# A change to a kernel

A Trainium2 kernel in raw Bass. Each change is traced through the code before it is run; then its result is given, and at the end why.

## The inputs

From the reference program:

~~~python
D_MODEL = 2048
BATCH = 1
SEQ = 256
DEPTH = 1
CHUNK = 64
D_MIX = D_MODEL
D_LRU = D_MIX // 2
D_POOL = D_MIX - D_LRU
LRU_HEADS = 16
LRU_HEAD_DIM = D_LRU // LRU_HEADS
CONV_WIDTH = 4
LRU_C = 8.0
POOL_WINDOWS = (2, 4, 8, 16)
POOL_GROUPS = len(POOL_WINDOWS)
POOL_GROUP_DIM = D_POOL // POOL_GROUPS
D_FF = ((8 * D_MODEL + 3 * 256 - 1) // (3 * 256)) * 256
N_MOD = 6
EPS = 1e-6
RET_HEADS = 4
RET_HEAD_DIM = 256
RET_WIDTH = RET_HEADS * RET_HEAD_DIM
RET_CHUNK = 128
RET_ROPE_THETA = 10000.0
MOBA_HEADS = 8
MOBA_HEAD_DIM = 128
MOBA_WIDTH = MOBA_HEADS * MOBA_HEAD_DIM
MOBA_BLOCK = 256
MOBA_TOPK = 3
MOBA_Q_CHUNK = 64
ROPE_THETA = 500000.0
ROT_DIM = MOBA_HEAD_DIM // 4
D_FF_2 = 5632
CONV_WIDTH_2 = 3
IN_SIZES = (RET_WIDTH, RET_WIDTH, RET_WIDTH, RET_WIDTH,
            MOBA_WIDTH, MOBA_WIDTH, MOBA_WIDTH,
            D_MODEL, D_MODEL)
IN_TOTAL = sum(IN_SIZES)
_drawn_inputs = setup_inputs
def setup_inputs(seed=0):
    out = dict(first_inputs(seed))
    for name, value in second_inputs(seed + 1).items():
        if name != "x":
            out[name + "_2"] = value
    return out
def setup_inputs(seed=0):
    import zlib
    import numpy as np
    out = dict(_drawn_inputs(seed))
    spreads = {}
    factors = {'g_norm_mix': 3.073,
     'b_conv': 3.804,
     'b_rg_a': 8.0,
     'b_rg_i': 8.0,
     'g_norm_ffn': 3.075,
     'ret_norm_w_2': 3.356,
     'conv_b_2': 8.0}
    for name, (base, spread) in spreads.items():
        noise = np.random.default_rng([zlib.crc32(name.encode()), seed]).standard_normal(out[name].shape)
        drawn = base * np.exp(spread * noise) if base else spread * noise
        out[name] = __import__('jax').numpy.asarray(drawn.astype(out[name].dtype))
    for name, factor in factors.items():
        out[name] = (out[name] * factor).astype(out[name].dtype)
    return out
~~~

## The kernel

This version passes the check below. Parts that the changes do not touch are left out, as marked.

~~~python
from contextlib import ExitStack
import concourse.bass as bass
import concourse.mybir as mybir
import numpy as np
F32 = mybir.dt.float32
F32R = mybir.dt.float32r
ACT = mybir.ActivationFunctionType
ALU = mybir.AluOpType
AX = mybir.AxisListType
P = 128
T = 256
D = 2048
DB = D // P
SLAB = 256
CHUNKS = 4
KT = DB // CHUNKS
RAW = 8
RING = 4
EPS = 1e-6
D_LRU = D // 2
LRU_HEAD = 64
LB = D_LRU // P
# ... lines 23 to 27 left out
N_MOD = 6
# ... lines 29 to 34 left out
IN_SLABS = (2 * D_LRU + D_LRU) // SLAB
OUT_SLABS = D // SLAB
# ... lines 37 to 71 stand in the diff
PARAMS = {}
_at = 0
for _name, _rows in (
    ("c", DB), ("b_ada", N_MOD * DB), ("g_norm_mix", DB), ("w_conv", CONV * LB), ("b_conv", LB), ("b_rg_a", LB),
# ... lines 76 to 79 left out
    PARAMS[_name] = (_at, _rows)
    _at += _rows
N_PARAMS = _at
class Steps:
    def __init__(self):
        self.base, self.done = 0, 0
# ... lines 86 to 90 left out
        self.base, self.done = self.outer + i * per, 0
    def leave(self, turns):
        assert self.done == self.per, (self.done, self.per)
        self.base, self.done = self.outer + turns * self.per, 0
def build(nc, dram, out):
    ctx = ExitStack()
    def at(name, shape, offset, dt=F32):
        return nc.alloc_sbuf_tensor_at(name, shape, dt, offset=offset)
    top = 16512
    def place(size):
        nonlocal top
        where, top = top, top + size
        return where
    raw = at("raw", [P, RAW, KT, SLAB], place(RAW * KT * SLAB * 4))
    split = at("split", [P, RING, KT, 2, SLAB], place(RING * KT * 2 * SLAB * 4), F32R)
    H_AT = place(DB * 2 * T * 4)
    h_s = at("h_s", [P, DB, 2, T], H_AT, F32R)
    MID = place(DB * 2 * T * 4)
# ... lines 109 to 112 left out
    val4 = at("val4", [P, 4, T], val_at)
    par = at("par", [P, N_PARAMS], place(N_PARAMS * 4))
    mod = at("mod", [P, N_MOD * DB], place(N_MOD * DB * 4))
# ... lines 116 to 122 stand in the diff
    lam_p = at("lam_p", [P, LB], place(32))
    lam_8 = at("lam_8", [P, LB], place(32))
    lam_n8 = at("lam_n8", [P, LB], place(32))
# ... lines 126 to 130 left out
    SSQ = place(2048)
    ssq = at("ssq", [P, 2, T], SSQ)
    RSTD = place(1024)
    rstd = at("rstd", [P, T], RSTD)
    F = place(0)
    mid_s = at("mid_s", [P, DB, 2, T], MID, F32R)
# ... lines 137 to 140 left out
    gate_i = at("gate_i", [P, LB, T], MID + 24576)
    qk_r = at("qk_r", [P, RET_HEADS, 2, 2, T], MID)
    o_r = at("o_r", [P, LB, 2, T], MID, F32R)
# ... lines 144 to 152 stand in the diff
    lru_t = at("lru_t", [P, LB, T], F + 28672)
    xc = at("xc", [P, LB, T], F + 36960)
# ... lines 155 to 171 left out
    ssq_gf = at("ssq_gf", [P, 2, T], F + 20480)
    rstd_h = at("rstd_h", [P, T], F + 47360)
# ... lines 174 to 177 left out
    assert F + 49504 <= nc.sbuf_usable_end, (F + 49504, nc.sbuf_usable_end)
    def col(name, k=0, n=1):
        a = PARAMS[name][0] + k
# ... lines 181 to 186 stand in the diff
    hi_ready = sem("hi_ready")
    lo_ready = sem("lo_ready")
# ... lines 189 to 192 left out
    x_loaded = sem("x_loaded")
    side_loaded = sem("side_loaded")
# ... lines 195 to 208 stand in the diff
    ssq_added = sem("ssq_added")
    gf_squared = sem("gf_squared")
# ... lines 211 to 213 left out
    ssq_summed = sem("ssq_summed")
    var_ready = sem("var_ready")
    std_ready = sem("std_ready")
    norm_t = sem("norm_t")
    norm_hi = sem("norm_hi")
    h_ready = sem("h_ready")
# ... lines 220 to 224 left out
    gates_read = sem("gates_read")
# ... lines 226 to 267 left out
    S_IN = 0
    S_OUT = S_IN + IN_SLABS
    S_FFN = S_OUT + OUT_SLABS
# ... lines 271 to 277 left out
        S, pairs = first, 0
# ... lines 279 to 283 left out
        for first in (S_FFN, S_FFN2):
# ... lines 285 to 290 left out
    def _(sp):
        sp.dma_start(par[:, :], dram["params"]).then_inc(params_loaded, 16)
        def load(pair, c, src, kt=KT):
            if not (isinstance(pair, int) and pair == 0):
                sp.wait_ge(lo_ready, 2 * CHUNKS * pair + c - RAW + 1)
            sp.dma_start(raw[:, c, 0:kt, :].rearrange("p k n -> p (k n)"), src).then_inc(raw_loaded[c], 16)
# ... lines 297 to 320 stand in the diff
            elif S < S_FFN:
                src = dram["w_out"][S - S_OUT, c]
            else:
                src = (dram["w_ffn_gate"], dram["w_ffn_up"])[S % 2][(S - S_FFN) // 2, c]
# ... lines 325 to 346 left out
        for j in range(4):
            sp.wait_ge(out_ready, j + 1)
            sp.dma_start(out.rearrange("(b p) t -> p b t", p=P)[:, 4 * j:4 * j + 4, :], out_t[:, 4 * j:4 * j + 4, :])\
              .then_inc(stored, 16)
        sp.wait_ge(stored, 64)
# ... lines 352 to 357 stand in the diff
        pool.memset(pool_x[:, :, 0:WPAD], 0.0).then_inc(constants, 1)
        pool.memset(pool_a[:, :, 0:WPAD], 0.0).then_inc(constants, 1)
        for n in range(16):
# ... lines 361 to 367 stand in the diff
                    .then_inc(side_loaded, 16)
        pool.wait_ge(chunk_used, CHUNKS * S_FFN)
        pool.dma_start(rope_r[:, :, :], dram["rope_r"]).then_inc(tables_loaded, 16)
        pool.dma_start(rope_m[:, :, :], dram["rope_m"]).then_inc(tables_loaded, 16)
        pool.dma_start(decay[:, :, :], dram["decay"]).then_inc(tables_loaded, 16)
        pool.dma_start(cmask[:, :], dram["cmask"]).then_inc(tables_loaded, 16)
        pool.dma_start(perm[:, :], dram["perm"]).then_inc(tables_loaded, 16)
    @block.tensor
    def _(pe):
        def slab(S, s, acts, kt=KT, guard=None, tok=False, rides=False, after=None):
            if not (isinstance(S, int) and S < 2):
                pe.wait_ge(evacuated, evac_count_of(S) - 1)
            for c in range(CHUNKS):
                if guard is not None:
# ... lines 382 to 388 stand in the diff
            pe.wait_ge(lo_ready, G + 1)
            for k in range(kt):
                start, stop = first and k == 0, last and k == kt - 1
                for b in range(2):
                    if tok:
                        pe.matmul(ps[:, s, b, :], acts[:, k0 + k, 0, b * P:(b + 1) * P],
                                  split[:, slot, k, :, :].rearrange("p h n -> p (h n)"), start=start, stop=False)
                        mm = pe.matmul(ps[:, s, b, 0:SLAB], acts[:, k0 + k, 1, b * P:(b + 1) * P],
                                       split[:, slot, k, 0, :], start=False, stop=stop)
                    else:
                        pe.matmul(ps[:, s, b, :], split[:, slot, k, 0, b * P:(b + 1) * P],
                                  acts[:, k0 + k, :, :].rearrange("p h t -> p (h t)"), start=start, stop=False)
                        mm = pe.matmul(ps[:, s, b, 0:T], split[:, slot, k, 1, b * P:(b + 1) * P],
                                       acts[:, k0 + k, 0, :], start=False, stop=stop)
            mm.then_inc(chunk_used, 1)
# ... lines 404 to 463 stand in the diff
                pe.wait_ge(side_loaded, 16 * 5)
            if q >= 1:
                pe.wait_ge(gates_read, q)
            for b in range(2):
                blk = 2 * q + b
                pe.matmul(pm[b][:, 0:T], rg_a[:, blk, :], xc[:, blk, :], start=True, stop=True)
                mm = pe.matmul(pm[b][:, T:2 * T], rg_i[:, blk, :], xc[:, blk, :], start=True, stop=True)
# ... lines 471 to 481 stand in the diff
            slab(S_IN + q, q % 2, h_s, guard=normed(0) if q == 0 else None, rides=True)
# ... lines 483 to 491 left out
        def ffn(first, k_h, n_sq, h_s, mid_s, n_in=None):
# ... lines 493 to 609 left out
        ffn(S_FFN2, 3, 4, mid_s, h_s, n_in=3)
    @block.scalar
    def _(act):
        def convert(pair, s, c, kt=KT):
            G = 2 * CHUNKS * pair + CHUNKS * s + c
            act.wait_ge(raw_loaded[CHUNKS * s + c], 16 * (pair + 1))
            if not (isinstance(pair, int) and G < RING):
                act.wait_ge(chunk_used, G - RING + 1)
            act.activation(split[:, c, 0:kt, 0, :], raw[:, CHUNKS * s + c, 0:kt, :], ACT.Copy).then_inc(hi_ready, 1)
        def copy_low(E, s, used):
# ... lines 620 to 622 left out
            act.activation(low[:, s, :, :], ps[:, s, :, T:2 * T], ACT.Copy).then_inc(low_copied, 1)
        offset = [0]
        def turn(pair, s, mid=None, kt_next=KT):
# ... lines 626 to 632 left out
            S = 2 * pair + s
            copy_low(S + offset[0], s, CHUNKS * S + CHUNKS)
# ... lines 635 to 649 stand in the diff
                k_h, dst, gains = pre
                for b in range(2 * j, 2 * j + 2):
                    act.activation(dst[:, b, 0, :], x_t[:, b, :], ACT.Copy, scale=gains[:, b:b + 1]).then_inc(norm_hi, 1)
                if k_h == 2:
                    for b in range(2):
                        sq = act.activation(sq_gf[:, j % 2, b, :], x_t[:, 2 * j + b, :], ACT.Square,
                                            scale=col("g_norm_final", 2 * j + b))
                    sq.then_inc(gf_squared, 1)
            act.activation(val[:, j % 2, :, :], x_t[:, 2 * j:2 * j + 2, :], ACT.Square).then_inc(squared, 1)
        def root(n):
            act.wait_ge(var_ready, n + 1)
# ... lines 661 to 677 stand in the diff
                act.wait_ge(ssq_added, j - 1)
            act.activation(val[:, j % 2, :, :], x_t[:, 2 * j:2 * j + 2, :], ACT.Square).then_inc(squared, 1)
# ... lines 680 to 687 stand in the diff
                blk = 2 * q + b
                act.activation(gate_r[:, blk, :], pm[b][:, 0:T], ACT.Sigmoid, bias=col("b_rg_a", blk))
                last = act.activation(gate_i[:, blk, :], pm[b][:, T:2 * T], ACT.Sigmoid, bias=col("b_rg_i", blk))
            last.then_inc(gates_read, 1)
        def lru_decay(half):
            if half == 0:
                act.wait_ge(lam_ready, 1)
                act.wait_ge(gates_read, 4)
                act.wait_ge(conv_ready, 4)
            for blk in range(4 * half, 4 * half + 4):
                act.activation(lru_t[:, blk, :], gate_r[:, blk, :], ACT.Tanh, scale=lam_n8[:, blk:blk + 1])
            for blk in range(4 * half, 4 * half + 4):
                last = act.activation(gate_r[:, blk, :], gate_r[:, blk, :], ACT.Exp, scale=lam_8[:, blk:blk + 1])
# ... lines 701 to 707 stand in the diff
                    lru_decay(q - 5)
# ... lines 709 to 723 left out
        def y_high(j):
            act.wait_ge(y_full, j + 1)
            act.activation(mid_s[:, LB + 2 * j:LB + 2 * j + 2, 0, :], xc[:, 2 * j:2 * j + 2, :], ACT.Copy).then_inc(y_hi, 1)
        def pool_high(g):
            act.wait_ge(pool_mm, g + 1)
# ... lines 729 to 735 stand in the diff
            turn(q // 2, q % 2, mid=first_mid(q))
        gelu(3)
        y_high(3)
        for q in range(OUT_SLABS):
# ... lines 740 to 746 stand in the diff
        def ffn(first, n_sq, pre=None):
            for g, gu, n, down, kt, pairs in groups(first):
                def hidden_pair(i, kt_next=KT, mid=None):
                    pair = i + gu // 2
                    def up_mid(c):
                        if c == 0 and first == S_FFN:
                            act.wait_ge(evacuated, pair * 2 + 1)
                            act.activation(val[:, 0, :, :], val[:, 0, :, :], ACT.Silu).then_inc(act_done, 1)
                        elif c == 0:
                            act.wait_ge(val_ready, i + (pairs + 1))
                            act.activation(conv_o[:, 0, :, :], conv_o[:, 0, :, :], ACT.Silu).then_inc(act_done, 1)
                        if mid is not None:
                            mid(2 * i + 1, c)
                    turn(pair, 0, mid=mid and (lambda c: mid(2 * i, c)))
                    turn(pair, 1, mid=up_mid, kt_next=kt_next)
                done = 0
# ... lines 763 to 769 stand in the diff
                with act.Fori(done, n - 1) as i:
                    hidden_pair(i)
                hidden_pair(n - 1, kt)
# ... lines 773 to 863 left out
    def _(dve):
        steps = Steps()
        def own(ins):
            ins.then_inc(dve_step, 1)
            dve.wait_ge(dve_step, steps.next())
        def convert(pair, s, c, kt=KT):
            G = 2 * CHUNKS * pair + CHUNKS * s + c
            dve.wait_ge(hi_ready, G + 1)
            dve.tensor_tensor(split[:, c, 0:kt, 1, :], raw[:, CHUNKS * s + c, 0:kt, :],
                              split[:, c, 0:kt, 0, :].bitcast(F32), ALU.subtract).then_inc(lo_ready, 1)
        def evacuate(E, s, dst, scale=None):
# ... lines 875 to 885 left out
            ins.then_inc(evacuated, 1)
            dve.wait_ge(evacuated, E + 1)
        offset = [0]
        def turn(pair, s, dst, mid=None, kt_next=KT, scale=None):
            for c in range(CHUNKS):
                if s == 0:
                    convert(pair, 1, c, kt_next)
                else:
                    convert(pair + 1, 0, c, kt_next)
# ... lines 895 to 936 stand in the diff
                dve.tensor_copy(ssq[:, :, :], val[:, 0, :, :]).then_inc(ssq_added, 1)
            else:
                dve.wait_ge(ssq_added, OUT_SLABS * n + j)
# ... lines 940 to 948 stand in the diff
        def inverse(n):
            dve.wait_ge(std_ready, n + 1)
            own(dve.reciprocal(rstd[:, :], rstd[:, :]))
# ... lines 952 to 976 stand in the diff
                if gate is None:
                    ins = dve.tensor_tensor(xs, xs, dst_val[:, b, :], ALU.add)
                else:
                    ins = dve.scalar_tensor_tensor(out=xs, in0=dst_val[:, b, :],
                                                   scalar=mod[:, gate * DB + 2 * k + b:gate * DB + 2 * k + b + 1],
                                                   in1=xs, op0=ALU.mult, op1=ALU.add)
            return ins
        dve.wait_ge(params_loaded, 16)
        dve.wait_ge(c_ready, 1)
# ... lines 986 to 998 stand in the diff
        dve.wait_ge(lam_exp, 1)
        own(dve.tensor_scalar(lam_z[:, :], lam_e[:, :], 2.0, None, ALU.add))
# ... lines 1001 to 1007 left out
        own(dve.scalar_tensor_tensor(out=lam_p[:, :], in0=lam_p[:, :], scalar=1.0, in1=lam_z[:, :],
                                     op0=ALU.add, op1=ALU.mult))
        own(dve.tensor_scalar(lam_e[:, :], lam, 0.0, None, ALU.min))
        own(dve.scalar_tensor_tensor(out=lam_z[:, :], in0=lam_p[:, :], scalar=-2.0, in1=lam_e[:, :],
# ... lines 1012 to 1030 stand in the diff
                for b in range(2):
                    blk = 2 * q + b
                    src = xr_pad[:, blk, tap:tap + T]
                    w = col("w_conv", tap * LB + blk)
                    if j == 0:
                        ins = dve.tensor_scalar(xc[:, blk, :], src, w, col("b_conv", blk), ALU.mult, ALU.add)
                    else:
                        ins = dve.scalar_tensor_tensor(out=xc[:, blk, :], in0=src, scalar=w, in1=xc[:, blk, :],
# ... lines 1039 to 1041 left out
            ins.then_inc(conv_ready, 1)
# ... lines 1043 to 1065 left out
        def y_low(j):
            dve.wait_ge(y_hi, j + 1)
            dve.tensor_tensor(mid_s[:, LB + 2 * j:LB + 2 * j + 2, 1, :], xc[:, 2 * j:2 * j + 2, :],
                              mid_s[:, LB + 2 * j:LB + 2 * j + 2, 0, :].bitcast(F32), ALU.subtract).then_inc(y_ready, 1)
        def windows(g):
# ... lines 1071 to 1078 left out
            for b in range(2):
                ins = dve.tensor_tensor(val[:, g % 2, b, 0:w - 1], head[:, b, :], inv_n[:, 0:w - 1], ALU.mult)
# ... lines 1081 to 1086 left out
            dve.wait_ge(pooled, g + 1)
# ... lines 1088 to 1100 stand in the diff
                    input_gate(q - 6)
                if c == 1 and q in (8, 9):
# ... lines 1103 to 1105 left out
                if c == 1 and q >= 9:
                    gated(q - 9)
# ... lines 1108 to 1114 stand in the diff
                dst = xr_pad[:, 2 * q:2 * q + 2, PAD:]
            elif q < 8:
# ... lines 1117 to 1125 left out
        def pre_low(pre, j):
            k_h, dst, gains = pre
            for b in range(2 * j, 2 * j + 2):
                dve.wait_ge(norm_hi, DB * k_h + b + 1)
                dve.scalar_tensor_tensor(out=dst[:, b, 1, :], in0=x_t[:, b, :], scalar=gains[:, b:b + 1],
                                         in1=dst[:, b, 0, :].bitcast(F32), op0=ALU.mult, op1=ALU.subtract).then_inc(h_ready, 1)
# ... lines 1132 to 1141 left out
        def residual_turn(S, k, gate, n_norm, pair, s, kt_next=KT, mid=None, last=False, pre=None):
# ... lines 1143 to 1172 left out
                    gained(k)
        def out_mid(q):
# ... lines 1175 to 1189 stand in the diff
                tap = CONV_2 - 1 - j
                for b in range(2):
                    src = up_pad[:, s, b, tap:tap + T]
# ... lines 1193 to 1195 left out
                    if j == 0:
                        bias = par[:, bass.ds(k + PARAMS["conv_b_2"][0], 1)]
# ... lines 1198 to 1203 left out
        def ffn(first, n_sq, gate, mid_s=mid_s, pre=None):
            scale = rstd if first == S_FFN2 else None
            for g, gu, n, down, kt, pairs in groups(first):
                h0 = (first == S_FFN2) * (FB // 2) + pairs
                def hidden_pair(i, kt_next=KT, mid=None):
                    pair = i + gu // 2
                    h = i + h0
                    if first == S_FFN:
                        turn(pair, 0, val[:, 0, :, :], mid=mid and (lambda c: mid(2 * i, c)))
                        turn(pair, 1, val[:, 1, :, :], mid=mid and (lambda c: mid(2 * i + 1, c)), kt_next=kt_next)
                        a, b = val[:, 0, :, :], val[:, 1, :, :]
                    else:
                        turn(pair, 0, up_pad[:, 0, :, PAD_2:], mid=mid, scale=scale)
                        conv_2(0, i + pairs).then_inc(val_ready, 1)
                        turn(pair, 1, up_pad[:, 1, :, PAD_2:], kt_next=kt_next, scale=scale)
                        own(conv_2(1, i + pairs))
                        a, b = conv_o[:, 0, :, :], conv_o[:, 1, :, :]
                    dve.wait_ge(act_done, h + 1 + act_before)
                    hid = (lambda part: mid_s[:, 2 * i:2 * i + 2, part, :]) if isinstance(i, int) else \
                        (lambda part: mid_s[:, bass.ds(i * 2, 2), part, :])
                    dve.tensor_tensor(hid(0), a, b, ALU.mult)
                    own(dve.tensor_tensor(b, a, b, ALU.mult))
                    dve.tensor_tensor(hid(1), b, hid(0).bitcast(F32), ALU.subtract).then_inc(mid_ready, 1)
                act_before = 0 if first == S_FFN else 4 + 16
                done = 0
                if first == S_FFN and g == 0:
# ... lines 1230 to 1236 stand in the diff
                        if c == 2:
# ... lines 1238 to 1240 left out
                    done = 1
# ... lines 1242 to 1248 left out
                if g == 0 and gate is not None:
                    dve.wait_ge(mod_ready, ADA_PARTS)
# ... lines 1251 to 1269 left out
        ffn(S_FFN, 2, 5, pre=(2, h_s, gain))
# ... lines 1271 to 1415 left out
        ffn(S_FFN2, 4, None, mid_s=h_s)
# ... lines 1417 to 1450 left out
    rows = [a[name].reshape(-1, P) for name in PARAMS]
# ... lines 1452 to 1470 left out
        at = 0
# ... lines 1472 to 1480 left out
    dram = {k[3:]: nc.dram_tensor(k, v.shape, F32, kind="ExternalInput").ap() for k, v in arrays.items()}
# ... lines 1482 to 1485 left out
~~~

## The check

Each version is built for the chip and then run in the instruction-level simulator with its race detector on. The run must end, and the outputs must be finite and agree with the reference within bounds. A version can fail by a data race, a semaphore race, a deadlock, NaN or inf, wrong values, a read of memory that it has not written, or a refusal by the build. The simulator fills memory that was never written with NaN and refuses most reads of bytes that still belong to an earlier tile.

## Change 1, to the kernel above

~~~diff
--- before.py
+++ after.py
@@ -37,35 +37,24 @@
 IN2_SLABS = (4 * 1024 + 3 * 1024 + 2 * D) // SLAB
 ADA_COLS = 1024
 ADA_PARTS = N_MOD * D // ADA_COLS
-ADA_FIRST = 4
-ADA_RING = 8
-RIDE_RING = 5
+ADA_FIRST = ADA_PARTS - 1
+RIDE_PARTS = range(ADA_FIRST, ADA_PARTS)
+ADA_ORDER = (2, 0, 3, 1, 4, 5, 8, 6, 9, 7, 10, 11)
+PIECES = DB // 2
+EARLY = 4
+EARLY_RING = 5
+LATE_RING = 3
 def _rides():
-    at = {S: ([0, 1, 2, 3], []) for S in range(5)}
-    at.update({5: ([0, 1, 2, 3], [3]), 6: ([0, 1, 2, 3], [1, 2, 3])})
-    for S in range(7, 19):
-        at[S] = ([0, 1, 2, 3], [3] if (S - 7) % 3 < 2 else [2, 3])
-    for S in range(20, 30):
-        at[S] = ([0, 1, 2] if S % 5 < 4 else [0, 1, 2, 3], [])
-    return [(S, c, engine) for S, chunks in sorted(at.items()) for c in range(CHUNKS)
-            for engine, mine in zip(("vector", "tensor"), chunks) if c in mine]
+    at = []
+    for n in range(EARLY, ADA_PARTS):
+        if n < 10:
+            at += [12 * (n - EARLY) + d for d in (0, 1, 2, 4, 5, 6, 8, 9)]
+        else:
+            at += [CHUNKS * 20 + 20 * (n - 10) + 2 * d for d in range(PIECES)]
+    return at
 RIDE_AT = _rides()
-RIDE_SLABS = RIDE_AT[-1][0] + 1
-RIDE_PARTS = range(ADA_FIRST, ADA_PARTS)
-assert len(RIDE_AT) == len(RIDE_PARTS) * DB
-def _pieces(part, engine=None):
-    first = (part - ADA_FIRST) * DB
-    return [p for p in range(first, first + DB) if engine in (None, RIDE_AT[p][2])]
-TURN_AT = {part: max(RIDE_AT[_pieces(part)[-1]][0] + 1, 5) for part in RIDE_PARTS}
-def _counts():
-    done = {"vector": ADA_FIRST * DB, "tensor": 0}
-    piece_count, part_count = {}, {}
-    for piece, (_, _, engine) in enumerate(RIDE_AT):
-        done[engine] += 1
-        piece_count[piece] = done[engine]
-        part_count[ADA_FIRST + piece // DB] = done["vector"]
-    return piece_count, part_count
-PIECE_COUNT, PART_COUNT = _counts()
+LAST_RIDE = {n: RIDE_AT[PIECES * (n - EARLY) + PIECES - 1] for n in range(EARLY, ADA_PARTS)}
+RIDE_SLABS = (LAST_RIDE[ADA_PARTS - 1] + 3) // CHUNKS + 1
 IN_ORDER = [*range(0, 4), *range(8, 12), *range(4, 8)]
 IN2_ORDER = [*range(16, 28), *range(0, 16), *range(28, 44)]
 V_SLABS = [*range(8, 12), *range(20, 24)]
@@ -116,7 +105,7 @@
     ident = at("ident", [P, P], place(P * 4))
     ones = at("ones", [P, P], place(P * 4))
     gain = at("gain", [P, DB], place(DB * 4))
-    c_act = at("c_act", [P, DB], place(DB * 4))
+    sel = at("sel", [P, 2], place(32))
     lam_e = at("lam_e", [P, LB], place(32))
     lam_z = at("lam_z", [P, LB], place(32))
     lam_q = at("lam_q", [P, LB], place(32))
@@ -144,9 +133,10 @@
     v_r = at("v_r", [P, 2, 1024], MID + 16384)
     g_r = at("g_r", [P, LB, T], MID + 24576)
     sig_m = at("sig_m", [P, DB, T], MID + 16384)
-    acc = at("acc", [P, 2, ADA_COLS], F)
-    ride = at("ride", [P, RIDE_RING, ADA_COLS], F + 8192)
-    ada = at("ada", [P, ADA_RING, ADA_COLS], H_AT)
+    ride = at("ride", [P, LATE_RING, 2, ADA_COLS], F)
+    ride_2 = at("ride_2", [P, EARLY_RING - LATE_RING, 2, ADA_COLS], MID + 16384)
+    row = at("row", [P, 512], F + 24576)
+    c_pad = at("c_pad", [P, DB, 32], F + 26624)
     w_pool = at("w_pool_sb", [P, 4, 2, 256], MID + 8192)
     PAD = CONV - 1
     xr_pad = at("xr_pad", [P, LB, PAD + T], F + 28672)
@@ -181,6 +171,8 @@
         return par[:, a:a + n]
     ps = ctx.enter_context(nc.psum_tensor("ps", [P, 2, 2, 512], F32))
     pm = [ctx.enter_context(nc.psum_tensor(f"pm{k}", [P, 512], F32)) for k in range(4)]
+    def ada_slot(slot):
+        return ride[:, slot, :, :] if slot < LATE_RING else ride_2[:, slot - LATE_RING, :, :]
     def sem(name):
         return ctx.enter_context(nc.semaphore(name))
     raw_loaded = [sem(f"raw_loaded{k}") for k in range(RAW)]
@@ -195,14 +187,11 @@
     tables_loaded = sem("tables_loaded")
     ident_loaded = sem("ident_loaded")
     constants = sem("constants")
-    ada_loaded = [sem(f"ada_loaded{k}") for k in range(ADA_RING)]
-    ride_loaded = [sem(f"ride_loaded{k}") for k in range(RIDE_RING)]
+    ada_loaded = [sem(f"ada_loaded{k}") for k in range(EARLY_RING)]
     c_ready = sem("c_ready")
-    ada_added = sem("ada_added")
     ada_multiplied = sem("ada_multiplied")
+    row_copied = sem("row_copied")
     ada_turned = sem("ada_turned")
-    row_copied = sem("row_copied")
-    row_turned = sem("row_turned")
     mod_ready = sem("mod_ready")
     squared = sem("squared")
     x_updated = sem("x_updated")
@@ -297,24 +286,24 @@
         def chunk(w, slab, c):
             return w[bass.ds(slab, 1), c].rearrange("a p n -> p (a n)")
         sp.dma_start(x_t[:, :, :], dram["x_fm"].rearrange("(b p) t -> p b t", p=P)).then_inc(x_loaded, 16)
-        for part in range(ADA_FIRST):
-            for k in range(DB):
-                if part * DB + k >= ADA_RING:
-                    sp.wait_ge(ada_added, part * DB + k - ADA_RING + 1)
-                sp.dma_start(ada[:, k % ADA_RING, :], dram["w_ada"][k * P:(k + 1) * P, part * ADA_COLS:(part + 1) * ADA_COLS])\
-                  .then_inc(ada_loaded[k % ADA_RING], 16)
+        def load_ada(slot, n, i):
+            part = ADA_ORDER[n]
+            rows = slice(2 * i * P, 2 * i * P + 2 * P)
+            src = dram["w_ada"][rows, part * ADA_COLS:(part + 1) * ADA_COLS] if part < ADA_FIRST else \
+                dram["w_ada_late"][rows, part - ADA_FIRST]
+            sp.dma_start(ada_slot(slot), src.rearrange("(k p) n -> p k n", p=P)).then_inc(ada_loaded[slot], 16)
+        for piece in range(EARLY * PIECES):
+            if piece >= EARLY_RING:
+                sp.wait_ge(ada_multiplied, piece - EARLY_RING + 1)
+            load_ada(piece % EARLY_RING, piece // PIECES, piece % PIECES)
         for c in range(2 * CHUNKS):
             load(0, c, dram["w_in"][c // CHUNKS, c % CHUNKS])
         done_pairs = -(-(RIDE_SLABS * CHUNKS + RAW) // (2 * CHUNKS))
         for G in range(RAW, done_pairs * 2 * CHUNKS):
-            for piece, (S, c, _) in enumerate(RIDE_AT):
-                if CHUNKS * S + c == G - RAW:
-                    part, k, last = ADA_FIRST + piece // DB, piece % DB, piece - RIDE_RING
-                    if last >= 0:
-                        sp.wait_ge(ada_added if RIDE_AT[last][2] == "vector" else ada_multiplied, PIECE_COUNT[last])
-                    sp.dma_start(ride[:, piece % RIDE_RING, :],
-                                 dram["w_ada_late"][k * P:(k + 1) * P, part - ADA_FIRST])\
-                      .then_inc(ride_loaded[piece % RIDE_RING], 16)
+            for r, at in enumerate(RIDE_AT):
+                if at == G - RAW:
+                    sp.wait_ge(ada_multiplied, EARLY * PIECES + max(r - LATE_RING + 1, 0))
+                    load_ada(r % LATE_RING, EARLY + r // PIECES, r % PIECES)
             S, c = G // CHUNKS, G % CHUNKS
             if S < S_OUT:
                 src = dram["w_in"][S, c]
@@ -352,6 +341,12 @@
     @block.gpsimd
     def _(pool):
         pool.memset(ones[:, :], 1.0).then_inc(constants, 1)
+        pool.memset(sel[:, :], 0.0).then_inc(constants, 1)
+        pool.memset(c_pad[:, :, :], 0.0).then_inc(constants, 1)
+        for h in range(2):
+            pool.wait_ge(constants, 3 + h)
+            pool.memset(sel[64 * h:64 * h + 64, h:h + 1], 1.0).then_inc(constants, 1)
+        pool.wait_ge(constants, 5)
         pool.memset(rg_a[:, :, :], 0.0).then_inc(constants, 1)
         pool.memset(rg_i[:, :, :], 0.0).then_inc(constants, 1)
         pool.memset(xr_pad[:, :, 0:PAD], 0.0).then_inc(constants, 1)
@@ -361,7 +356,7 @@
             pool.memset(inv_n[:, n:n + 1], 1.0 / (n + 1)).then_inc(constants, 1)
         pool.dma_start(ident[:, :], dram["ident"]).then_inc(ident_loaded, 16)
         pool.dma_start(w_pool[:, :, :, :], dram["w_pool"].rearrange("g (k p) n -> p g k n", p=P)).then_inc(side_loaded, 16)
-        pool.wait_ge(constants, 3)
+        pool.wait_ge(constants, 7)
         for w, sb in ((dram["w_rg_a"], rg_a), (dram["w_rg_i"], rg_i)):
             for k in range(2):
                 pool.dma_start(sb[64 * k:64 * k + 64, :, 64 * k:64 * k + 64], w[k].rearrange("h i j -> i h j"))\
@@ -382,7 +377,7 @@
                     guard(c)
                 multiply(CHUNKS * S + c, c, s, acts, c * kt, kt, c == 0, c == CHUNKS - 1, tok)
                 if rides:
-                    multiply_rides(S, c)
+                    ride_along(CHUNKS * S + c)
                 if after is not None:
                     after(c)
         def multiply(G, slot, s, acts, k0, kt, first, last, tok=False):
@@ -404,60 +399,61 @@
         offset = [0]
         def evac_count_of(S):
             return S + offset[0]
-        def turn_ada(part, parity, added):
-            pe.wait_ge(ada_added, added)
-            for j in range(8):
-                mm = pe.matmul(pm[3][:, 8 * parity + j:8 * parity + j + 1], acc[:, parity, j * P:(j + 1) * P],
-                               ones[:, 0:1], start=True, stop=True)
+        def multiply_ada(n, i, slot, times):
+            if i == 0 and n > 0:
+                pe.wait_ge(row_copied, n)
+            pe.wait_ge(ada_loaded[slot], 16 * times)
+            piece = ada_slot(slot)
+            for e in range(2):
+                for h in range(2):
+                    g = 32 * (2 * h + e)
+                    if ADA_ORDER[n] < ADA_FIRST:
+                        moving = piece[:, e, 512 * h:512 * h + 512]
+                    else:
+                        moving = piece[:, e, :].rearrange("q (p j) -> q j p", j=8)[:, 4 * h:4 * h + 4, :]
+                    mm = pe.matmul(pm[2][g:g + 32, :], c_pad[:, 2 * i + e, :], moving,
+                                   start=(i == 0), stop=(i == PIECES - 1))
+            mm.then_inc(ada_multiplied, 1)
+        def turn_ada(n):
+            pe.wait_ge(row_copied, n + 1)
+            if n >= 2:
+                pe.wait_ge(mod_ready, n - 1)
+            for j in range(4):
+                a = 8 * (n % 2) + 2 * j
+                mm = pe.matmul(pm[3][:, a:a + 2], row[:, j * P:(j + 1) * P], sel[:, :], start=True, stop=True)
             mm.then_inc(ada_turned, 1)
-        def row_free(part):
-            if part == ADA_FIRST:
-                pe.wait_ge(gates_read, 4)
-            else:
-                pe.wait_ge(row_copied, part - ADA_FIRST)
-        def multiply_rides(S, c):
-            for piece, at in enumerate(RIDE_AT):
-                if at == (S, c, "tensor"):
-                    part, slot = ADA_FIRST + piece // DB, piece % RIDE_RING
-                    first = piece == _pieces(part, "tensor")[0]
-                    if first:
-                        row_free(part)
-                    pe.wait_ge(ride_loaded[slot], 16 * (piece // RIDE_RING + 1))
-                    for j in range(2):
-                        mm = pe.matmul(pm[j][0:1, :], c_act[:, piece % DB:piece % DB + 1], ride[:, slot, j * 512:(j + 1) * 512],
-                                       start=first, stop=False)
-                    mm.then_inc(ada_multiplied, 1)
-            for part in RIDE_PARTS:
-                if (TURN_AT[part], 1) == (S, c):
-                    if not _pieces(part, "tensor"):
-                        row_free(part)
-                    pe.wait_ge(ada_added, PART_COUNT[part])
-                    for j in range(2):
-                        mm = pe.matmul(pm[j][0:1, :], ones[:, 0:1], acc[:, part % 2, j * 512:(j + 1) * 512],
-                                       start=not _pieces(part, "tensor"), stop=True)
-                    mm.then_inc(ada_turned, 1)
+        def ride_along(G):
+            for r, at in enumerate(RIDE_AT):
+                if at == G:
+                    slot = r % LATE_RING
+                    before = len(range(slot, EARLY * PIECES, EARLY_RING))
+                    multiply_ada(EARLY + r // PIECES, r % PIECES, slot, before + r // LATE_RING + 1)
+            for n, at in LAST_RIDE.items():
+                if at + 2 == G:
+                    turn_ada(n)
         def sum_squares(n):
             pe.wait_ge(ssq_added, OUT_SLABS * (n + 1))
             if n == 2:
                 pe.wait_ge(gf_added, OUT_SLABS)
-                pe.matmul(pm[2][:, T:2 * T], ones[:, :], ssq_gf[:, 0, :], start=True, stop=False)
-                pe.matmul(pm[2][:, T:2 * T], ones[:, :], ssq_gf[:, 1, :], start=False, stop=True)
-            pe.matmul(pm[2][:, 0:T], ones[:, :], ssq[:, 0, :], start=True, stop=False)
-            pe.matmul(pm[2][:, 0:T], ones[:, :], ssq[:, 1, :], start=False, stop=True).then_inc(ssq_summed, 1)
+                pe.matmul(pm[1][:, T:2 * T], ones[:, :], ssq_gf[:, 0, :], start=True, stop=False)
+                pe.matmul(pm[1][:, T:2 * T], ones[:, :], ssq_gf[:, 1, :], start=False, stop=True)
+            pe.matmul(pm[1][:, 0:T], ones[:, :], ssq[:, 0, :], start=True, stop=False)
+            pe.matmul(pm[1][:, 0:T], ones[:, :], ssq[:, 1, :], start=False, stop=True).then_inc(ssq_summed, 1)
         def normed(k, n=None):
             def guard(c):
                 if n is not None and c == 2:
                     sum_squares(n)
                 pe.wait_ge(h_ready, DB * k + KT * (c + 1))
             return guard
-        pe.wait_ge(constants, 1)
+        pe.wait_ge(constants, 5)
         pe.wait_ge(c_ready, 1)
-        for part in range(ADA_FIRST):
-            if part == 0:
-                sum_squares(0)
-            if part >= 2:
-                pe.wait_ge(mod_ready, part - 1)
-            turn_ada(part, part % 2, (part + 1) * DB)
+        for n in range(EARLY):
+            for i in range(PIECES):
+                piece = n * PIECES + i
+                multiply_ada(n, i, piece % EARLY_RING, piece // EARLY_RING + 1)
+                if (n, i) == (0, 4):
+                    sum_squares(0)
+            turn_ada(n)
         def gates(q):
             pe.wait_ge(conv_ready, q + 1)
             if q == 0:
@@ -471,11 +467,13 @@
             mm.then_inc(gates_mm, 1)
         def pool_product(g):
             pe.wait_ge(pooled, g + 1)
-            if g >= 1:
+            if g == 0:
+                pe.wait_ge(gates_read, 4)
+            else:
                 pe.wait_ge(pool_ready, g)
             for b in range(2):
                 for k in range(2):
-                    mm = pe.matmul(pm[2][:, b * T:(b + 1) * T], w_pool[:, g, k, b * P:(b + 1) * P],
+                    mm = pe.matmul(pm[0][:, b * T:(b + 1) * T], w_pool[:, g, k, b * P:(b + 1) * P],
                                    val[:, g % 2, k, :], start=(k == 0), stop=(k == 1))
             mm.then_inc(pool_mm, 1)
         for q in range(IN_SLABS):
@@ -635,15 +633,15 @@
         def last_turn(pair, s):
             S = 2 * pair + s
             copy_low(S + offset[0], s, CHUNKS * S + CHUNKS)
-        def turn_rows(S, c):
-            for i, part in enumerate(RIDE_PARTS):
-                if (TURN_AT[part], 1) == (S, c):
-                    act.wait_ge(ada_turned, part + 1)
-                    for j in range(2):
-                        row = act.activation(acc[0:1, part % 2, j * 512:(j + 1) * 512], pm[j][0:1, :], ACT.Copy)
-                    row.then_inc(row_copied, 1)
-                    act.wait_ge(row_copied, i + 1)
-                    act.dma_start(mod[:, part * 8:(part + 1) * 8], acc[0:1, part % 2, :]).then_inc(row_turned, 16)
+        def copy_row(n):
+            act.wait_ge(ada_multiplied, PIECES * (n + 1))
+            if n >= 1:
+                act.wait_ge(ada_turned, n)
+            act.activation(row[:, :], pm[2][:, :], ACT.Copy).then_inc(row_copied, 1)
+        def copy_rides(S, c):
+            for n, at in LAST_RIDE.items():
+                if at + 1 == CHUNKS * S + c:
+                    copy_row(n)
         def square(n, j, pre=None):
             act.wait_ge(x_updated, OUT_SLABS * (n - 1) + j + 1)
             if pre is not None:
@@ -661,17 +659,17 @@
             if n == 2:
                 act.activation(rstd_h[:, :], rstd_h[:, :], ACT.Sqrt)
             act.activation(rstd[:, :], rstd[:, :], ACT.Sqrt).then_inc(std_ready, 1)
-        def norm(n, k, shift, convert_first=False):
-            if n > 0:
-                root(n)
+        def norm_block(k, shift, b):
+            act.wait_ge(norm_t, DB * k + b + 1)
+            act.activation(h_s[:, b, 0, :], val4[:, b % 4, :], ACT.Identity,
+                           bias=mod[:, shift * DB + b:shift * DB + b + 1]).then_inc(norm_hi, 1)
+        def norm(n, k, shift):
+            root(n)
             for b in range(DB):
-                act.wait_ge(norm_t, DB * k + b + 1)
-                act.activation(h_s[:, b, 0, :], val4[:, b % 4, :], ACT.Identity,
-                               bias=mod[:, shift * DB + b:shift * DB + b + 1]).then_inc(norm_hi, 1)
-                if convert_first and b in (3, 7, 11):
-                    convert(0, 0, (b + 1) // 4)
+                norm_block(k, shift, b)
         act.wait_ge(params_loaded, 16)
-        act.activation(c_act[:, :], col("c", 0, DB), ACT.Silu).then_inc(c_ready, 1)
+        act.wait_ge(constants, 3)
+        act.activation(c_pad[:, :, 0], col("c", 0, DB), ACT.Silu).then_inc(c_ready, 1)
         act.wait_ge(x_loaded, 16)
         for j in range(OUT_SLABS):
             if j >= 2:
@@ -680,8 +678,17 @@
         root(0)
         act.wait_ge(lam_abs, 1)
         act.activation(lam_e[:, :], lam_p[:, :], ACT.Exp, scale=-1.0).then_inc(lam_exp, 1)
+        copy_row(0)
+        copy_row(1)
+        for b in range(LB):
+            norm_block(0, 0, b)
+        copy_row(2)
         convert(0, 0, 0)
-        norm(0, 0, 0, convert_first=True)
+        copy_row(3)
+        for b in range(LB, DB):
+            norm_block(0, 0, b)
+            if b in (8, 11, 14):
+                convert(0, 0, (b - 5) // 3)
         def sigmoids(q):
             act.wait_ge(gates_mm, q + 1)
             for b in range(2):
@@ -701,7 +708,7 @@
             last.then_inc(decays, 1)
         def first_mid(q):
             def mid(c):
-                turn_rows(S_IN + q, c)
+                copy_rides(S_IN + q, c)
                 if c == 0 and 2 <= q <= 5:
                     sigmoids(q - 2)
                 if c == 2 and q in (5, 6):
@@ -729,7 +736,7 @@
             if g == 1:
                 act.wait_ge(mult_sq, 2)
             for b in range(2):
-                ins = act.activation(mid_s[:, 2 * g + b, 0, :], pm[2][:, b * T:(b + 1) * T], ACT.Copy,
+                ins = act.activation(mid_s[:, 2 * g + b, 0, :], pm[0][:, b * T:(b + 1) * T], ACT.Copy,
                                      scale=col("ls_pool", 2 * g + b))
             ins.then_inc(pool_hi, 1)
         for q in range(IN_SLABS):
@@ -740,7 +747,7 @@
             def mid(c):
                 if c == 0 and q >= 1:
                     square(1, q - 1)
-                turn_rows(S_OUT + q, c)
+                copy_rides(S_OUT + q, c)
             turn((S_OUT + q) // 2, q % 2, mid)
         square(1, OUT_SLABS - 1)
         norm(1, 1, 3)
@@ -763,7 +770,7 @@
                 if first == S_FFN and g == 0:
                     done = (RIDE_SLABS + 2 - S_FFN) // 2
                     for i in range(done):
-                        hidden_pair(i, mid=lambda slab, c: turn_rows(S_FFN + slab, c))
+                        hidden_pair(i, mid=lambda slab, c: copy_rides(S_FFN + slab, c))
                 elif g == 0:
                     done = 1
                     hidden_pair(0, mid=lambda slab, c: root(3) if (slab, c) == (0, 2) else None)
@@ -895,42 +902,16 @@
                 if mid is not None:
                     mid(c)
             evacuate(2 * pair + s + offset[0], s, dst, scale)
-        def add_ada(part, k, first, piece, loaded, times, added):
-            sums = acc[:, part % 2, :]
-            dve.wait_ge(loaded, 16 * times)
-            if first:
-                if part >= ADA_FIRST + 2:
-                    dve.wait_ge(row_turned, 16 * (part - 1 - ADA_FIRST))
-                elif part >= 2:
-                    dve.wait_ge(ada_turned, part - 1)
-                dve.tensor_scalar(sums, piece, c_act[:, k:k + 1], None, ALU.mult).then_inc(ada_added, 1)
-            else:
-                dve.wait_ge(ada_added, added - 1)
-                dve.scalar_tensor_tensor(out=sums, in0=piece, scalar=c_act[:, k:k + 1], in1=sums,
-                                         op0=ALU.mult, op1=ALU.add).then_inc(ada_added, 1)
-        def add_first(part, k):
-            slot = k % ADA_RING
-            add_ada(part, k, k == 0, ada[:, slot, :], ada_loaded[slot], part * (DB // ADA_RING) + (k // ADA_RING + 1),
-                    part * DB + k + 1)
-        def finish_rows(S):
-            for i, part in enumerate(RIDE_PARTS):
-                if TURN_AT[part] + 1 == S:
-                    dve.wait_ge(row_turned, 16 * (i + 1))
-                    dve.tensor_tensor(mod[:, part * 8:part * 8 + 8], mod[:, part * 8:part * 8 + 8],
-                                      col("b_ada", part * 8, 8), ALU.add).then_inc(mod_ready, 1)
-        def add_rides(S, c):
-            if c == 0 and S != S_FFN:
-                finish_rows(S)
-            for piece, at in enumerate(RIDE_AT):
-                if at == (S, c, "vector"):
-                    part, slot = ADA_FIRST + piece // DB, piece % RIDE_RING
-                    add_ada(part, piece % DB, piece == _pieces(part, "vector")[0], ride[:, slot, :], ride_loaded[slot],
-                            piece // RIDE_RING + 1, PIECE_COUNT[piece])
-        def finish_ada(part, parity):
-            dve.wait_ge(ada_turned, part + 1)
-            a = PARAMS["b_ada"][0]
-            dve.tensor_tensor(mod[:, part * 8:part * 8 + 8], pm[3][:, 8 * parity:8 * parity + 8],
-                              par[:, part * 8 + a:part * 8 + a + 8], ALU.add).then_inc(mod_ready, 1)
+        def finish_ada(n):
+            part, a = ADA_ORDER[n], 8 * (n % 2)
+            dve.wait_ge(ada_turned, n + 1)
+            dve.tensor_tensor(mod[:, part * 8:part * 8 + 8].rearrange("p (h j) -> p h j", h=2),
+                              pm[3][:, a:a + 8].rearrange("p (j h) -> p h j", h=2),
+                              col("b_ada", part * 8, 8).rearrange("p (h j) -> p h j", h=2), ALU.add).then_inc(mod_ready, 1)
+        def finish_rides(S, c):
+            for n, at in LAST_RIDE.items():
+                if at + 3 == CHUNKS * S + c:
+                    finish_ada(n)
         def add_squares(n, j):
             dve.wait_ge(squared, OUT_SLABS * n + j + 1)
             if j == 0:
@@ -940,9 +921,9 @@
                 dve.tensor_tensor(ssq[:, :, :], ssq[:, :, :], val[:, j % 2, :, :], ALU.add).then_inc(ssq_added, 1)
         def variance(n):
             dve.wait_ge(ssq_summed, n + 1)
-            var = dve.tensor_scalar(rstd[:, :], pm[2][:, 0:T], 1.0 / D, EPS, ALU.mult, ALU.add)
+            var = dve.tensor_scalar(rstd[:, :], pm[1][:, 0:T], 1.0 / D, EPS, ALU.mult, ALU.add)
             if n == 2:
-                own(dve.tensor_scalar(rstd_h[:, :], pm[2][:, T:2 * T], 1.0 / D, None, ALU.mult))
+                own(dve.tensor_scalar(rstd_h[:, :], pm[1][:, T:2 * T], 1.0 / D, None, ALU.mult))
                 var = dve.scalar_tensor_tensor(out=rstd_h[:, :], in0=rstd[:, :], scalar=EPS, in1=rstd_h[:, :],
                                                op0=ALU.mult, op1=ALU.add)
             var.then_inc(var_ready, 1)
@@ -952,25 +933,22 @@
         def inv_rms(n):
             variance(n)
             inverse(n)
-        def norm(n, k, shift, convert_first=False):
-            if n > 0:
-                inv_rms(n)
+        def norm(k, shift, blocks, after=lambda b: None):
             def lo(b):
                 dve.wait_ge(norm_hi, DB * k + b + 1)
                 dve.scalar_tensor_tensor(out=h_s[:, b, 1, :], in0=val4[:, b % 4, :],
                                          scalar=mod[:, shift * DB + b:shift * DB + b + 1],
                                          in1=h_s[:, b, 0, :].bitcast(F32), op0=ALU.add, op1=ALU.subtract).then_inc(h_ready, 1)
-            for b in range(DB):
+            for b in blocks:
                 if b >= 4:
                     dve.wait_ge(h_ready, DB * k + b - 3)
                 dve.scalar_tensor_tensor(out=val4[:, b % 4, :], in0=x_t[:, b, :], scalar=gain[:, b:b + 1],
                                          in1=rstd[:, :], op0=ALU.mult, op1=ALU.mult).then_inc(norm_t, 1)
-                if b >= 1:
+                if b > blocks[0]:
                     lo(b - 1)
-                if convert_first and b in (4, 8, 12):
-                    convert(0, 0, b // 4)
-            lo(DB - 1)
-            dve.wait_ge(h_ready, DB * (k + 1))
+                after(b)
+            lo(blocks[-1])
+            dve.wait_ge(h_ready, DB * k + blocks[-1] + 1)
         def residual(S, gate, k, dst_val):
             for b in range(2):
                 xs = x_t[:, 2 * k + b, :]
@@ -986,13 +964,7 @@
         dve.wait_ge(x_loaded, 16)
         for j in range(OUT_SLABS):
             add_squares(0, j)
-        for k in range(DB):
-            add_first(0, k)
         inv_rms(0)
-        for k in range(DB):
-            add_first(1, k)
-            if k == 4:
-                finish_ada(0, 0)
         lam = col("lru_lambda", 0, LB)
         dve.scalar_tensor_tensor(out=lam_p[:, :], in0=lam, scalar=-1.0, in1=lam, op0=ALU.mult, op1=ALU.max)\
            .then_inc(lam_abs, 1)
@@ -1012,19 +984,24 @@
                                      op0=ALU.mult, op1=ALU.add))
         own(dve.tensor_scalar(lam_8[:, :], lam_z[:, :], LRU_C, None, ALU.mult))
         dve.tensor_scalar(lam_n8[:, :], lam_z[:, :], -LRU_C, None, ALU.mult).then_inc(lam_ready, 1)
-        for part in range(2, ADA_FIRST):
-            for k in range(DB):
-                add_first(part, k)
-                if k == 4:
-                    finish_ada(part - 1, 1 - part % 2)
+        def modulated_gain(scale, name, first, n):
+            own(dve.scalar_tensor_tensor(out=gain[:, first:first + n], in0=mod[:, scale * DB + first:scale * DB + first + n],
+                                         scalar=1.0, in1=col(name, first, n), op0=ALU.add, op1=ALU.mult))
+        def first_converts(b):
+            if b in (9, 12, 15):
+                convert(0, 0, (b - 6) // 3)
+        finish_ada(0)
+        finish_ada(1)
+        dve.wait_ge(mod_ready, 2)
+        modulated_gain(1, "g_norm_mix", 0, LB)
+        norm(0, 0, range(LB))
+        finish_ada(2)
+        dve.wait_ge(mod_ready, 3)
+        modulated_gain(1, "g_norm_mix", LB, LB)
         convert(0, 0, 0)
-        finish_ada(ADA_FIRST - 1, 1)
+        finish_ada(3)
         dve.wait_ge(mod_ready, 4)
-        def modulated_gain(scale, name):
-            own(dve.scalar_tensor_tensor(out=gain[:, :], in0=mod[:, scale * DB:(scale + 1) * DB], scalar=1.0,
-                                         in1=col(name, 0, DB), op0=ALU.add, op1=ALU.mult))
-        modulated_gain(1, "g_norm_mix")
-        norm(0, 0, 0, convert_first=True)
+        norm(0, 0, range(LB, DB), first_converts)
         def conv(q):
             for j in range(CONV):
                 tap = CONV - 1 - j
@@ -1088,13 +1065,13 @@
         def pool_low(g):
             dve.wait_ge(pool_hi, g + 1)
             for b in range(2):
-                ins = dve.scalar_tensor_tensor(out=mid_s[:, 2 * g + b, 1, :], in0=pm[2][:, b * T:(b + 1) * T],
+                ins = dve.scalar_tensor_tensor(out=mid_s[:, 2 * g + b, 1, :], in0=pm[0][:, b * T:(b + 1) * T],
                                                scalar=col("ls_pool", 2 * g + b), in1=mid_s[:, 2 * g + b, 0, :].bitcast(F32),
                                                op0=ALU.mult, op1=ALU.subtract)
             ins.then_inc(pool_ready, 1)
         def first_mid(q):
             def mid(c):
-                add_rides(S_IN + q, c)
+                finish_rides(S_IN + q, c)
                 if c == 0 and q in (6, 7):
                     multiplier(q - 6)
                 if c == 2 and q in (6, 7):
@@ -1108,7 +1085,7 @@
                 if c == 3 and q >= 9:
                     y_low(q - 9)
             return mid
-        dve.wait_ge(constants, 22)
+        dve.wait_ge(constants, 26)
         own(dve.memset(pool_b[:, :, 0:WPAD], 0.0))
         for q in range(IN_SLABS):
             if q < 4:
@@ -1175,15 +1152,15 @@
             def mid(c):
                 if c == 0 and q == 0:
                     y_low(3)
-                add_rides(S_OUT + q, c)
+                finish_rides(S_OUT + q, c)
             return mid
         dve.wait_ge(mod_ready, 6)
         for q in range(OUT_SLABS):
             residual_turn(S_OUT + q, q, 2, 1, (S_OUT + q) // 2, q % 2, mid=out_mid(q))
-        finish_rows(S_FFN)
         dve.wait_ge(mod_ready, 10)
-        modulated_gain(4, "g_norm_ffn")
-        norm(1, 1, 3)
+        modulated_gain(4, "g_norm_ffn", 0, DB)
+        inv_rms(1)
+        norm(1, 3, range(DB))
         def conv_2(s, i):
             base = s * FB
             for j in range(CONV_2):
@@ -1230,7 +1207,7 @@
                     done = (RIDE_SLABS + 2 - S_FFN) // 2
                     for i in range(done):
                         def mid(slab, c):
-                            add_rides(S_FFN + slab, c)
+                            finish_rides(S_FFN + slab, c)
                         hidden_pair(i, mid=mid)
                 elif g == 0:
                     def mid(c):
~~~

### Trace

1. Hunks in order.
   - Constants: ADA_FIRST becomes 11; ADA_ORDER and LAST_RIDE are new.
   - Buffers: `sel` replaces `c_act`; `ride`, `ride_2`, `row` and `c_pad` replace `acc`, `ride` and `ada`.
   - Semaphores: five `ada_loaded`; `ada_added`, `ride_loaded` and `row_turned` are gone.
   - SP: 256-row pieces, new slot waits.
   - Pool: memsets of `sel` and `c_pad`; counts 7 and 26.
   - PE: `multiply_ada` into pm[2], `turn_ada` into pm[3], `sum_squares` on pm[1], `pool_product` on pm[0].
   - ACT: `copy_row`, split first norm.
   - DVE: `finish_ada`, norm over block ranges, reordered start.

2. Space. `ride` takes 3*2*1024*4 = 24576 bytes from F, `row` ends at F+26624, and `c_pad` (16*32*4 = 2048) ends at F+28672, where `xr_pad` starts. The old `acc` plus `ride` ended at the same byte. `ride_2` covers MID+16384 to MID+32768, and `w_pool` ends at MID+16384. `gate_i` at MID+24576 is written after PE has passed every early piece. Some aliases stand on omitted lines.

3. Pool counts. `ones`, `sel` and `c_pad` give 3. Waits at 3 and 4 precede the two half memsets, giving 5. rg_a and rg_i give 7, three pads 10, and sixteen `inv_n` 26. ACT waits for 3 before writing `c_pad[:, :, 0]`; PE waits for 5 and `c_ready`. Both new operands are fully written first.

4. Arithmetic. With g = 32*(2h+e), each matmul writes 32 partitions: row g holds the sum, the other 31 are zero. The four (h, e) pairs fill four quadrants. Does `start=(i == 0)` of one clear another? The Trainium skill's PSUM page puts the zero region at bank × written quadrants, so no. It also permits different column tiles in one bank. `sel` adds partitions 0–63 for h=0 and 64–127 for h=1, so pm[3] column a+2j+h holds half h, block j. `finish_ada` reads "(j h) -> p h j" into mod column 4h+j. Correct.

5. Late part 11. The old row DMA into `mod[:, part*8:(part+1)*8]` shows column p*8+j held block j, partition p. The view "q (p j) -> q j p" with 4h:4h+4 restores that order: 4*128 = 512 moving elements against 512 outputs. The operand has three dimensions and the output two; element counts agree and no printed rule forbids it. The host array is on omitted lines.

6. Ride positions. n=4 uses 0,1,2,4,5,6,8,9; n=9 ends at 69; n=10 runs 80..94; n=11 runs 100..114. RIDE_SLABS = 117//4+1 = 30, so done = (32-20)//2 = 6, covering slabs 20..31. The last finish is at 117, slab 29. mod_ready reaches 6 at chunk 24 (before slab 12) and 10 at chunk 72 (slab 18, before the wait after slab 19).

7. Load slots. Early piece 5 waits for count 1, piece 31 for 27. Late r=0 waits for 32, r=3 for 33, the last r=63 for 93. Times for slots 0, 1, 2 start after 7, 7, 6 early loads, and `len(range(slot, 32, 5))` gives those. Each slot has its own semaphore and one load in flight.

8. Can the ride chain deadlock? For n=4, PE multiplies the last piece at chunk 9. ACT copies in its mid of chunk 10, after converting chunk 14, which needs chunk_used 11. PE turns at 11, whose rides follow the chunk's multiply. DVE finishes at 12. Piece i=0 of n=5 at chunk 12 needs row_copied 5. Every wait points backwards.

9. Early start. ACT does copy_row(0) and copy_row(1), then blocks 0..7; DVE does finish 0 and 1, gain 0..7, norm. copy_row(2) lets PE start n=3, SP then issues the remaining pieces and raw chunk 0, and ACT's convert(0,0,0) passes. Then copy_row(3), turn 3, finish 3. ACT converts after b = 8, 11, 14; DVE after 9, 12, 15, both giving c = 1, 2, 3. No cycle. Parts 2 and 0 serve scale and shift of blocks 0..7, parts 3 and 1 the rest; mod_ready 2, 3, 4 match those reads.

10. `row` reuse: `copy_row(n)` waits for ada_turned n, so the previous turn has read it. pm[2] reuse: i==0 waits for row_copied n. pm[1]: DVE's variance(0) read precedes conv_ready, which gates(0) awaits. pm[0]: `gates_read, 4` precedes the first pool product, then `pool_ready`. Closed.

11. pm[3] parity. `turn_ada(n)` waits for `mod_ready, n - 1`, which covers finish(n-2), the same columns. But finish(n-1) reads the other eight columns of the same bank. Formerly `ada_added (part+1)*DB` followed finish(part-1) in DVE order; that wait is gone. For n=1, PE needs row_copied 2, and ACT's copy_row(1) depends on no DVE step after finish(0). So turn(1) and finish(0) are unordered at bank level. For n=2, copy_row(2) follows blocks that need norm_t, after finish(1), so it is ordered. For n=3, copy_row(3) needs nothing after finish(2), so it is unordered again. Rides are ordered by lo_ready.

12. Do those two pairs meet? Bytes are disjoint: columns 0..7 against 8..15. The skill raises a collision only when both engines access one bank × quadrant at once. Between turn(0) and turn(1) lie eight 1 MiB pieces, several microseconds at the skill's DMA rate, while DVE needs little beyond the small lambda steps before finish(0). DVE may reach finish(2) late, since norm blocks 0..7 precede it, but copy_row(2) itself waits for block 7's norm_t, so DVE is near its end; turn(3) again lies eight pieces later. Actual overlap is improbable, though a detector keyed on bank order alone would object.

13. Weighing. Arithmetic, slots, counts and waits all close. The riskiest new access is turn(1) on pm[3] beside finish(0): the bytes are disjoint, columns 8..15 against 0..7, and the eight intervening pieces separate the bank accesses in time. The three-dimensional moving operand is a lesser build risk. The forecast is a pass, with a bank race as the main alternative.

Verdict before the run: it passes the check (chance of passing: 69 in 100).

### Result

The version failed with a data race.

~~~text
PsumBankConflict: PSUM bank conflict (core 0): PE WRITE(pm3) and the earlier DVE READ(pm3) both use PSUM bank 7, partitions 0-31, and nothing orders them: the earlier instruction is DVE instruction #29 and engine PE is only synchronized with DVE instructions through #11.
Prior Instruction I-14282 : DVE TensorTensor wait:S[ada_turned]>=1 out=[dt.float32@mod_57_set+16:[[96, 128], [1, 8]]] in=[dt.float32@pm3_set:[[512, 128], [1, 2], [2, 4]], dt.float32@par_56_set+32:[[640, 128], [1, 8]]] op=AluOpType.add  update:S[mod_ready]++1
Current Instruction I-1729 :  PE Matmult wait:S[row_copied]>=2 out=[dt.float32@pm3_set+8:[[512, 128], [1, 2]]] in=[dt.float32@sel_61_set:[[2, 128], [1, 2]], dt.float32@row_88_set:[[512, 128], [1, 128]]] start_tensor_calc=True stop_tensor_calc=True tile_size=(128, 128) tile_position=(0, 0) 
~~~

## Trying a fix

Step 11 found it: PE's write to pm3 columns 2-3 is `turn_ada(1)`, held by `row_copied` 2; DVE #29, reading columns 0-7, is `finish_ada(0)`. PE knows DVE only through #11. `turn_ada(n)` must wait for `mod_ready` n, which orders n=3 too.

~~~diff
--- before.py
+++ after.py
@@ -417,6 +417,6 @@
         def turn_ada(n):
             pe.wait_ge(row_copied, n + 1)
-            if n >= 2:
-                pe.wait_ge(mod_ready, n - 1)
+            if n >= 1:
+                pe.wait_ge(mod_ready, n)
             for j in range(4):
                 a = 8 * (n % 2) + 2 * j
~~~

`finish_ada(n-1)` raises `mod_ready` to n, so every turn now follows the preceding read of pm3. That finish needs only `ada_turned` n, already given, so no cycle arises; for rides it stands at least eight chunks before the next turn. The next increment follows the turn itself, so the count does not race. Remaining risk is a second fault hidden behind this one, perhaps at an omitted use of a moved bank or buffer. Chance of passing: 84 in 100.

The patched version passed the check.

The passing run bears out the added order; the patched version was not run on a chip. The patch cures the fault and gives up the overlap of a turn with the preceding bias add. The same `mod_ready` wait before ACT's `copy_row(n)` would also order the pair. One reading in the try is false: with `a = 8 * (n % 2) + 2 * j`, turn 1 first writes columns 8–9, not 2–3.

## Why change 1 failed

The deciding rule is in the message and in the Trainium skill's PSUM page: guard by bank × quadrant, not by address. Before the change, `turn_ada` waited for `ada_added` at `(part + 1) * DB`, which DVE reached only after `finish_ada(part - 1, ...)` at `k == 4`. On a chip an actual overlap raises `PSUM_COLLISION` and can corrupt the read. Eight pieces separate turn 0 from turn 1, so an overlap looks unlikely; not run.

The trace in hindsight. Step 11 found the exact pair: "turn(1) and finish(0) are unordered at bank level". Step 12 then closed it with "several microseconds at the skill's DMA rate", and step 13 said "the eight intervening pieces separate the bank accesses in time". Elapsed time was taken for order, although the check runs a race detector, and the PSUM page asks for a semaphore guard per bank × quadrant. Step 12 even said a detector keyed on bank order "would object", and the forecast was still a pass. Step 13's "waits all close" is false, since step 11 had left two pairs unordered.

Step 5's "column p*8+j" has to be read as a column of the old 1024-element row, not of `mod`. Its conclusion stands.

To carry over. When work moves from DVE to PE and a DVE-raised wait such as `ada_added` goes with it, follow each remaining wait from PE's PSUM write back to the last read or write of the same bank × quadrant by DVE or ACT, other columns included. A long stretch of work between the two is not an order.
